# Gain computation for modulated RMS norms in layers where only the latent stream is normalised

A Trainium2 kernel in Tile, reviewed for correctness before it was run.

## The reference

~~~python
import jax, jax.numpy as jnp
from jax import lax
import numpy as np
D_MODEL = 1024
BATCH = 1
SEQ = 512
DEPTH = 4
CTX_LEN = 256
GRID_W = 64
N_MIXERS = 3
WIDTH = D_MODEL
POOL_WINDOWS = (2, 4, 8, 16)
N_POOL_GROUPS = 4
POOL_GROUP = WIDTH // N_POOL_GROUPS
HEAD_DIM = 64
N_HEADS = WIDTH // HEAD_DIM
WIN_ROWS_MAX = 8
WIN_COLS = 16
CONV_WIDTH = 3
EPS = 1e-6
N_POOL_LAYERS = (DEPTH + 2) // 3
N_NA_LAYERS = (DEPTH + 1) // 3
N_CONV_LAYERS = DEPTH // 3
def _rmsnorm(x, g):
    xf = x.astype(jnp.float32)
    y = xf * lax.rsqrt(jnp.mean(xf * xf, axis=-1, keepdims=True) + EPS)
    return (y * g.astype(jnp.float32)).astype(x.dtype)
def _modulation(cond, w, b):
    m = jax.nn.silu(cond) @ w + b
    return jnp.split(m, 3, axis=-1)
def _centred_mean(u, w):
    b_, l_, c_ = u.shape
    cs = jnp.concatenate([jnp.zeros((b_, 1, c_), jnp.float32),
                          jnp.cumsum(u.astype(jnp.float32), axis=1)], axis=1)
    t = jnp.arange(l_)
    lo = jnp.clip(t - w // 2, 0, l_)
    hi = jnp.clip(t + w // 2, 0, l_)
    cnt = (hi - lo).astype(jnp.float32)
    return ((cs[:, hi] - cs[:, lo]) / cnt[None, :, None]).astype(u.dtype)
def _pool_mixer(h, w_in, w_grp, scale, w_out):
    u, g = jnp.split(h @ w_in, 2, axis=-1)
    b_, l_, _ = u.shape
    ug = u.reshape(b_, l_, N_POOL_GROUPS, POOL_GROUP)
    pooled = jnp.stack([_centred_mean(ug[:, :, i], w) for i, w in enumerate(POOL_WINDOWS)], axis=2)
    mixed = jnp.einsum('blgc,gcd->blgd', pooled - ug, w_grp).reshape(b_, l_, WIDTH)
    return (mixed * scale * jax.nn.silu(g)) @ w_out
def _dwconv3(y, w, b):
    out = lax.conv_general_dilated(y, w[:, None, :], window_strides=(1,), padding=((1, 1),),
                                   dimension_numbers=('NWC', 'WIO', 'NWC'),
                                   feature_group_count=WIDTH)
    return out + b
def _conv_mixer(h, w_in, conv_w, conv_b, w_out):
    bg, cg, v, g = jnp.split(h @ w_in, 4, axis=-1)
    y = bg * _dwconv3(cg * v, conv_w, conv_b)
    return (y * jax.nn.silu(g)) @ w_out
def _na_mixer(h, hc, w_in, rpb, w_out, need_ctx_out):
    b_, l_, _ = h.shape
    rows = l_ // GRID_W
    wr = min(WIN_ROWS_MAX, rows)
    q, k, v, g = jnp.split(h @ w_in, 4, axis=-1)
    q = q.reshape(b_, rows, GRID_W, N_HEADS, HEAD_DIM) * HEAD_DIM ** -0.5
    k = k.reshape(b_, rows, GRID_W, N_HEADS, HEAD_DIM)
    v = v.reshape(b_, rows, GRID_W, N_HEADS, HEAD_DIM)
    if need_ctx_out:
        qc, kc, vc, gc = jnp.split(hc @ w_in, 4, axis=-1)
    else:
        kc, vc = jnp.split(hc @ w_in[:, WIDTH:3 * WIDTH], 2, axis=-1)
    n_ctx = hc.shape[1]
    kc = kc.reshape(b_, n_ctx, N_HEADS, HEAD_DIM)
    vc = vc.reshape(b_, n_ctx, N_HEADS, HEAD_DIM)
    r = jnp.arange(rows)
    row_idx = jnp.clip(r - wr // 2, 0, rows - wr)[:, None] + jnp.arange(wr)[None, :]
    col = jnp.arange(GRID_W)
    col_idx = jnp.clip(col - WIN_COLS // 2, 0, GRID_W - WIN_COLS)[:, None] + jnp.arange(WIN_COLS)[None, :]
    sel = jax.nn.one_hot(col_idx, GRID_W, dtype=h.dtype)
    kb = k[:, row_idx]
    vb = v[:, row_idx]
    s_blk = jnp.einsum('brqhd,brikhd->bhrqik', q, kb)
    s_loc = jnp.einsum('bhrqik,qjk->bhrqij', s_blk, sel).astype(jnp.float32)
    dr_idx = row_idx - r[:, None] + WIN_ROWS_MAX - 1
    dc_idx = col_idx - col[:, None] + WIN_COLS - 1
    bias = rpb[:, dr_idx[:, None, :, None], dc_idx[None, :, None, :]].astype(jnp.float32)
    s_loc = s_loc + bias[None]
    s_ctx = jnp.einsum('brqhd,bchd->bhrqc', q, kc).astype(jnp.float32)
    n_loc = wr * WIN_COLS
    logits = jnp.concatenate([s_loc.reshape(b_, N_HEADS, rows, GRID_W, n_loc), s_ctx], axis=-1)
    p = jax.nn.softmax(logits, axis=-1).astype(v.dtype)
    p_loc = p[..., :n_loc].reshape(b_, N_HEADS, rows, GRID_W, wr, WIN_COLS)
    p_ctx = p[..., n_loc:]
    p_blk = jnp.einsum('bhrqij,qjk->bhrqik', p_loc, sel)
    o = jnp.einsum('bhrqik,brikhd->brqhd', p_blk, vb) + jnp.einsum('bhrqc,bchd->brqhd', p_ctx, vc)
    y = (o.reshape(b_, l_, WIDTH) * jax.nn.silu(g)) @ w_out
    yc = None
    if need_ctx_out:
        qc = qc.reshape(b_, n_ctx, N_HEADS, HEAD_DIM) * HEAD_DIM ** -0.5
        sc = jnp.einsum('bqhd,bkhd->bhqk', qc, kc).astype(jnp.float32)
        pc = jax.nn.softmax(sc, axis=-1).astype(vc.dtype)
        oc = jnp.einsum('bhqk,bkhd->bqhd', pc, vc).reshape(b_, n_ctx, WIDTH)
        yc = (oc * jax.nn.silu(gc)) @ w_out
    return y, yc
def first_inputs(seed: int = 0) -> dict:
    key = jax.random.key(seed)
    ks = jax.random.split(key, 20)
    nrm = jax.random.normal
    d, w = D_MODEL, WIDTH
    return {
        "x": nrm(ks[0], (BATCH, SEQ, d), jnp.float32),
        "c": nrm(ks[1], (BATCH, d), jnp.float32),
        "ctx": nrm(ks[2], (BATCH, CTX_LEN, d), jnp.float32),
        "c_ctx": nrm(ks[3], (d,), jnp.float32),
        "norm_g": 1.0 + 0.02 * nrm(ks[4], (DEPTH, d), jnp.float32),
        "ada_w": 0.5 * d ** -0.5 * nrm(ks[5], (DEPTH, d, 3 * d), jnp.float32),
        "ada_b": 0.01 * nrm(ks[6], (DEPTH, 3 * d), jnp.float32),
        "pool_w_in": d ** -0.5 * nrm(ks[7], (N_POOL_LAYERS, d, 2 * w), jnp.float32),
        "pool_w_grp": POOL_GROUP ** -0.5 * nrm(ks[8], (N_POOL_LAYERS, N_POOL_GROUPS, POOL_GROUP, POOL_GROUP), jnp.float32),
        "pool_scale": 1.0 + 0.1 * nrm(ks[9], (N_POOL_LAYERS, w), jnp.float32),
        "pool_w_out": w ** -0.5 * nrm(ks[10], (N_POOL_LAYERS, w, d), jnp.float32),
        "na_w_in": d ** -0.5 * nrm(ks[11], (N_NA_LAYERS, d, 4 * w), jnp.float32),
        "na_rpb": 0.1 * nrm(ks[12], (N_NA_LAYERS, N_HEADS, 2 * WIN_ROWS_MAX - 1, 2 * WIN_COLS - 1), jnp.float32),
        "na_w_out": w ** -0.5 * nrm(ks[13], (N_NA_LAYERS, w, d), jnp.float32),
        "conv_w_in": d ** -0.5 * nrm(ks[14], (N_CONV_LAYERS, d, 4 * w), jnp.float32),
        "conv_dw": CONV_WIDTH ** -0.5 * nrm(ks[15], (N_CONV_LAYERS, CONV_WIDTH, w), jnp.float32),
        "conv_db": 0.01 * nrm(ks[16], (N_CONV_LAYERS, w), jnp.float32),
        "conv_w_out": w ** -0.5 * nrm(ks[17], (N_CONV_LAYERS, w, d), jnp.float32),
        "final_g": 1.0 + 0.02 * nrm(ks[18], (d,), jnp.float32),
    }
def first_block(x, c, ctx, c_ctx, norm_g, ada_w, ada_b, pool_w_in, pool_w_grp, pool_scale, pool_w_out,
              na_w_in, na_rpb, na_w_out, conv_w_in, conv_dw, conv_db, conv_w_out, final_g):
    last_ctx_reader = max([i for i in range(DEPTH) if i % N_MIXERS == 1], default=-1)
    for i in range(DEPTH):
        kind, j = i % N_MIXERS, i // N_MIXERS
        update_ctx = i < last_ctx_reader
        shift, scale, gate = _modulation(c, ada_w[i], ada_b[i])
        hx = _rmsnorm(x, norm_g[i]) * (1.0 + scale[:, None]) + shift[:, None]
        if kind == 1 or update_ctx:
            cshift, cscale, cgate = _modulation(c_ctx, ada_w[i], ada_b[i])
            hc = _rmsnorm(ctx, norm_g[i]) * (1.0 + cscale) + cshift
        if kind == 0:
            yx = _pool_mixer(hx, pool_w_in[j], pool_w_grp[j], pool_scale[j], pool_w_out[j])
            if update_ctx:
                yc = _pool_mixer(hc, pool_w_in[j], pool_w_grp[j], pool_scale[j], pool_w_out[j])
        elif kind == 1:
            yx, yc = _na_mixer(hx, hc, na_w_in[j], na_rpb[j], na_w_out[j], update_ctx)
        else:
            yx = _conv_mixer(hx, conv_w_in[j], conv_dw[j], conv_db[j], conv_w_out[j])
            if update_ctx:
                yc = _conv_mixer(hc, conv_w_in[j], conv_dw[j], conv_db[j], conv_w_out[j])
        x = x + gate[:, None] * yx
        if update_ctx:
            ctx = ctx + cgate * yc
    return _rmsnorm(x, final_g)
DEPTH_2 = 2
AXIS_DIM = HEAD_DIM // 2
ATTN_WIDTH = D_MODEL // 2
N_Q_HEADS = ATTN_WIDTH // HEAD_DIM
N_KV_HEADS = N_Q_HEADS // 4
KV_WIDTH = N_KV_HEADS * HEAD_DIM
FOURIER_WIDTH = D_MODEL // 4
FOURIER_GROUP = 64
N_FOURIER_GROUPS = FOURIER_WIDTH // FOURIER_GROUP
GMLP_WIDTH = D_MODEL // 4
GMLP_HEAD = 64
N_GMLP_HEADS = GMLP_WIDTH // GMLP_HEAD
CHUNK = 128
Q_BLOCK = 128
MIX_WIDTH = ATTN_WIDTH + FOURIER_WIDTH + GMLP_WIDTH
IN_WIDTH = ATTN_WIDTH + 2 * KV_WIDTH + FOURIER_WIDTH + 2 * GMLP_WIDTH
SPLITS = [ATTN_WIDTH, ATTN_WIDTH + KV_WIDTH, ATTN_WIDTH + 2 * KV_WIDTH,
          ATTN_WIDTH + 2 * KV_WIDTH + FOURIER_WIDTH,
          ATTN_WIDTH + 2 * KV_WIDTH + FOURIER_WIDTH + GMLP_WIDTH]
D_FF = 4 * D_MODEL
ROPE_THETA = 10000.0
def rms_norm(x, g):
    xf = x.astype(jnp.float32)
    y = xf * lax.rsqrt(jnp.mean(xf * xf, axis=-1, keepdims=True) + EPS)
    return (y * g.astype(jnp.float32)).astype(x.dtype)
def modulate(h, shift, scale):
    return h * (1 + scale) + shift
def adaln(cond, w, b):
    return jnp.split(jax.nn.silu(cond) @ w + b, 6, axis=-1)
def axial_rope_tables(n, dtype):
    rows = n // GRID_W
    row = jnp.repeat(jnp.arange(rows, dtype=jnp.float32), GRID_W)
    col = jnp.tile(jnp.arange(GRID_W, dtype=jnp.float32), rows)
    inv = ROPE_THETA ** (-jnp.arange(0, AXIS_DIM, 2, dtype=jnp.float32) / AXIS_DIM)
    ar = (row[:, None] * inv)[:, None, :]
    ac = (col[:, None] * inv)[:, None, :]
    return tuple(t.astype(dtype) for t in (jnp.cos(ar), jnp.sin(ar), jnp.cos(ac), jnp.sin(ac)))
def rope_1d(x, cos, sin):
    x1, x2 = jnp.split(x, 2, axis=-1)
    return jnp.concatenate([x1 * cos - x2 * sin, x1 * sin + x2 * cos], axis=-1)
def apply_axial_rope(x, tabs):
    cr, sr, cc, sc = tabs
    xr, xc = jnp.split(x, 2, axis=-1)
    return jnp.concatenate([rope_1d(xr, cr, sr), rope_1d(xc, cc, sc)], axis=-1)
def heads(t, h):
    return t.reshape(t.shape[0], t.shape[1], h, HEAD_DIM)
def attend(q, k, v):
    s = jnp.einsum('bqkgd,btkd->bkgqt', q, k).astype(jnp.float32) * (HEAD_DIM ** -0.5)
    p = jax.nn.softmax(s, axis=-1).astype(v.dtype)
    return jnp.einsum('bkgqt,btkd->bqkgd', p, v)
def latent_attention(q, k, v):
    b, s, hq, d = q.shape
    g = hq // N_KV_HEADS
    nblk = s // Q_BLOCK
    qb = q.reshape(b, nblk, Q_BLOCK, N_KV_HEADS, g, d).transpose(1, 0, 2, 3, 4, 5)
    out = lax.map(lambda qblk: attend(qblk, k, v), qb)
    return out.transpose(1, 0, 2, 3, 4, 5).reshape(b, s, hq * d)
def context_attention(q, k, v):
    b, n, hq, d = q.shape
    g = hq // N_KV_HEADS
    return attend(q.reshape(b, n, N_KV_HEADS, g, d), k, v).reshape(b, n, hq * d)
def fourier_mix(f):
    b, n, _ = f.shape
    fg = f.astype(jnp.float32).reshape(b, n, N_FOURIER_GROUPS, FOURIER_GROUP)
    y = jnp.fft.fft2(fg, axes=(1, 3), norm='ortho').real
    return y.reshape(b, n, FOURIER_WIDTH).astype(f.dtype)
def chunk_spatial_gate(u, v, v_g, w_s, b_s):
    b, n, _ = u.shape
    u = jax.nn.gelu(u)
    vh = jax.nn.gelu(v).reshape(b, n // CHUNK, CHUNK, N_GMLP_HEADS, GMLP_HEAD)
    vh = rms_norm(vh, v_g.reshape(N_GMLP_HEADS, GMLP_HEAD))
    sp = jnp.einsum('hpq,bcqhd->bcphd', w_s, vh) + b_s.T[None, None, :, :, None]
    return u * sp.reshape(b, n, GMLP_WIDTH)
def squared_relu_mlp(h, w1, w2):
    return jnp.square(jax.nn.relu(h @ w1)) @ w2
def layer(x, ctx, c, c_ctx, w_ada, b_ada, g1, g2, w_in, q_g, k_g, v_g, w_s, b_s, w_out, w1, w2, update_ctx):
    sh1, sc1, gt1, sh2, sc2, gt2 = [m[:, None, :] for m in adaln(c, w_ada, b_ada)]
    csh1, csc1, cgt1, csh2, csc2, cgt2 = adaln(c_ctx, w_ada, b_ada)
    px = modulate(rms_norm(x, g1), sh1, sc1) @ w_in
    pc = modulate(rms_norm(ctx, g1), csh1, csc1) @ w_in
    qx, kx, vx, fx, ux, gvx = jnp.split(px, SPLITS, axis=-1)
    qc, kc, vc, fc, uc, gvc = jnp.split(pc, SPLITS, axis=-1)
    tabs = axial_rope_tables(x.shape[1], x.dtype)
    qx = apply_axial_rope(rms_norm(heads(qx, N_Q_HEADS), q_g), tabs)
    kx = apply_axial_rope(rms_norm(heads(kx, N_KV_HEADS), k_g), tabs)
    kc = rms_norm(heads(kc, N_KV_HEADS), k_g)
    vx = heads(vx, N_KV_HEADS)
    vc = heads(vc, N_KV_HEADS)
    k_all = jnp.concatenate([kc, kx], axis=1)
    v_all = jnp.concatenate([vc, vx], axis=1)
    mix_x = jnp.concatenate([latent_attention(qx, k_all, v_all),
                             fourier_mix(fx),
                             chunk_spatial_gate(ux, gvx, v_g, w_s, b_s)], axis=-1) @ w_out
    x = x + gt1 * mix_x
    x = x + gt2 * squared_relu_mlp(modulate(rms_norm(x, g2), sh2, sc2), w1, w2)
    if update_ctx:
        qc = rms_norm(heads(qc, N_Q_HEADS), q_g)
        mix_c = jnp.concatenate([context_attention(qc, kc, vc),
                                 fourier_mix(fc),
                                 chunk_spatial_gate(uc, gvc, v_g, w_s, b_s)], axis=-1) @ w_out
        ctx = ctx + cgt1 * mix_c
        ctx = ctx + cgt2 * squared_relu_mlp(modulate(rms_norm(ctx, g2), csh2, csc2), w1, w2)
    return x, ctx
def second_inputs(seed: int = 0) -> dict:
    key = jax.random.key(seed)
    ks = jax.random.split(key, 17)
    f32 = jnp.float32
    n = lambda k, s: jax.random.normal(k, s, dtype=f32)
    return {
        'x': n(ks[0], (BATCH, SEQ, D_MODEL)),
        'c': n(ks[1], (BATCH, D_MODEL)),
        'ctx': n(ks[2], (BATCH, CTX_LEN, D_MODEL)),
        'c_ctx': n(ks[3], (D_MODEL,)),
        'w_ada': n(ks[4], (DEPTH_2, D_MODEL, 6 * D_MODEL)) * (0.5 * D_MODEL ** -0.5),
        'b_ada': n(ks[5], (DEPTH_2, 6 * D_MODEL)) * 0.01,
        'norm1_g': 1.0 + 0.02 * n(ks[6], (DEPTH_2, D_MODEL)),
        'norm2_g': 1.0 + 0.02 * n(ks[7], (DEPTH_2, D_MODEL)),
        'w_in': n(ks[8], (DEPTH_2, D_MODEL, IN_WIDTH)) * D_MODEL ** -0.5,
        'q_norm_g': 1.0 + 0.02 * n(ks[9], (DEPTH_2, HEAD_DIM)),
        'k_norm_g': 1.0 + 0.02 * n(ks[10], (DEPTH_2, HEAD_DIM)),
        'gmlp_v_g': 1.0 + 0.02 * n(ks[11], (DEPTH_2, GMLP_WIDTH)),
        'w_spatial': n(ks[12], (DEPTH_2, N_GMLP_HEADS, CHUNK, CHUNK)) * CHUNK ** -0.5,
        'b_spatial': n(ks[13], (DEPTH_2, N_GMLP_HEADS, CHUNK)) * 0.02,
        'w_out': n(ks[14], (DEPTH_2, MIX_WIDTH, D_MODEL)) * MIX_WIDTH ** -0.5,
        'w_mlp1': n(ks[15], (DEPTH_2, D_MODEL, D_FF)) * D_MODEL ** -0.5,
        'w_mlp2': n(ks[16], (DEPTH_2, D_FF, D_MODEL)) * D_FF ** -0.5,
    }
def second_block(x, c, ctx, c_ctx, w_ada, b_ada, norm1_g, norm2_g, w_in, q_norm_g, k_norm_g, gmlp_v_g,
              w_spatial, b_spatial, w_out, w_mlp1, w_mlp2):
    for l in range(DEPTH_2):
        x, ctx = layer(x, ctx, c, c_ctx, w_ada[l], b_ada[l], norm1_g[l], norm2_g[l], w_in[l],
                       q_norm_g[l], k_norm_g[l], gmlp_v_g[l], w_spatial[l], b_spatial[l], w_out[l],
                       w_mlp1[l], w_mlp2[l], l < DEPTH_2 - 1)
    return x
def setup_inputs(seed=0):
    out = dict(first_inputs(seed))
    for name, value in second_inputs(seed + 1).items():
        if name != "x":
            out[name + "_2"] = value
    return out
def reference(
    x, c, ctx, c_ctx, norm_g, ada_w, ada_b, pool_w_in, pool_w_grp, pool_scale, pool_w_out,
    na_w_in, na_rpb, na_w_out, conv_w_in, conv_dw, conv_db, conv_w_out, final_g, c_2, ctx_2,
    c_ctx_2, w_ada_2, b_ada_2, norm1_g_2, norm2_g_2, w_in_2, q_norm_g_2, k_norm_g_2, gmlp_v_g_2,
    w_spatial_2, b_spatial_2, w_out_2, w_mlp1_2, w_mlp2_2,
):
    x = first_block(
        x, c, ctx, c_ctx, norm_g, ada_w, ada_b, pool_w_in, pool_w_grp, pool_scale, pool_w_out,
        na_w_in, na_rpb, na_w_out, conv_w_in, conv_dw, conv_db, conv_w_out, final_g,
    )
    return second_block(
        x, c_2, ctx_2, c_ctx_2, w_ada_2, b_ada_2, norm1_g_2, norm2_g_2, w_in_2, q_norm_g_2,
        k_norm_g_2, gmlp_v_g_2, w_spatial_2, b_spatial_2, w_out_2, w_mlp1_2, w_mlp2_2,
    )
_drawn_inputs = setup_inputs
def setup_inputs(seed=0):
    import zlib
    import numpy as np
    out = dict(_drawn_inputs(seed))
    spreads = {}
    factors = {'ctx': 2.821,
     'norm_g': 4.098,
     'ada_b': 3.607,
     'na_rpb': 8.0,
     'conv_db': 8.0,
     'final_g': 2.781,
     'ctx_2': 5.621,
     'norm1_g_2': 8.0,
     'norm2_g_2': 4.55,
     'q_norm_g_2': 8.0,
     'k_norm_g_2': 8.0,
     'gmlp_v_g_2': 8.0,
     'b_spatial_2': 8.0}
    for name, (base, spread) in spreads.items():
        noise = np.random.default_rng([zlib.crc32(name.encode()), seed]).standard_normal(out[name].shape)
        drawn = base * np.exp(spread * noise) if base else spread * noise
        out[name] = __import__('jax').numpy.asarray(drawn.astype(out[name].dtype))
    for name, factor in factors.items():
        out[name] = (out[name] * factor).astype(out[name].dtype)
    return out
~~~

## The kernel before

This version read memory that it had not written, or went out of bounds:

~~~text
RuntimeError: Attempt to read data for sbuf tensor arena_61 (id: 6) accessed memory that's partially uninitialized
~~~

Parts that the change does not touch are left out, as marked.

~~~python
import numpy as np
import concourse.bacc as bacc
import concourse.bass as bass
import concourse.tile as tile
from concourse import bass_utils, mybir
F32 = mybir.dt.float32
F32R = mybir.dt.float32r
BF16 = mybir.dt.bfloat16
AF = mybir.ActivationFunctionType
ALU = mybir.AluOpType
AX = mybir.AxisListType
D = 1024
SX = 512
SC = 256
EPS = 1e-6
NEG = -3e38
PCOL = {}
_n = 0
for _name, _w in (
    ("norm_g", 32), ("final_g", 8), ("pool_scale", 16), ("conv_dw", 24), ("conv_db", 8),
    ("norm1", 16), ("norm2", 16), ("c", 8), ("c_ctx", 8),
    ("ada_b", 96), ("b_ada_2", 96),
# ... lines 23 to 25 left out
NPAR = _n
IDENT, ONES, SEL, EDGE, PAR = 0, 128, 256, 260, 324
MOD = PAR + NPAR
GT = MOD + 384
SMALL = GT + 64
XB = 1472
CB = XB + 8 * SX
WR = CB + 8 * SC
NW = 3
ADS = WR + NW * 1024
JUNK = ADS + 1024
FB = JUNK + 256
FTOT = FB + 5760
NSMALL = XB - SMALL
WH, WL = 0, NW * 1024
RB = 2 * NW * 1024
RTOT = RB + 29312
class Kern:
# ... lines 44 to 80 left out
    def touch(self, b, n):
        self.clock += 1
        for i in range(b, b + n):
            self.stamp[i] = self.clock
    def par(self, name, i=0, n=1):
        o = PAR + PCOL[name] + i
        return self.A[:, o:o + n]
# ... lines 88 to 122 left out
    def split(self, h, lo, src):
        nc = self.nc
        nc.scalar.activation(out=h, in_=src, func=AF.Copy)
        nc.vector.tensor_tensor(out=lo, in0=src, in1=h.bitcast(F32), op=ALU.subtract)
    def mod(self, slot):
        return self.s(MOD + (0, 48, 96, 144, 192, 288)[slot], 48 if slot < 4 else 96).rearrange(
            "p (t c) -> p t c", c=2)
    def ada_cond(self, half, conds):
        nc = self.nc
        for i, c in enumerate(conds):
            v = self.s(ADS + i * 512, 512)
            nc.sync.dma_start(v, self.I["cond"][c:c + 1, half * 512:(half + 1) * 512].to_broadcast([128, 512]))
            nc.scalar.activation(out=v, in_=v, func=AF.Silu)
    def ada(self, src, half, pair, slot, bias, off, nctx):
        nc = self.nc
        raw = self.raw()
        nc.sync.dma_start(raw, src[half, pair])
        m = self.mod(slot)
        for e in range(2):
            t = 2 * pair + e
            w = raw[:, e * 512:(e + 1) * 512]
            for c in reversed(range(2 if t < nctx else 1)):
                o = w if c == 0 else self.s(JUNK, 256).bitcast(BF16)
                init = self.par(bias, off + t) if half == 0 else m[:, t, c:c + 1]
                nc.vector.tensor_tensor_reduce(out=o, in0=w, in1=self.s(ADS + c * 512, 512), scale=1.0, scalar=init,
                                               op0=ALU.mult, op1=ALU.add, accum_out=m[:, t, c:c + 1])
    def plan(self, layers, pairs=None, conds=(0, 1)):
        for half in range(2):
# ... lines 151 to 155 left out
                    self.queue.append(lambda half=half, src=src, p=p, i=i, bias=bias, off=off, nctx=nctx:
                                      self.ada(src, half, p, i, bias, off, nctx))
    def fill(self, sites=1):
        if self.sites > 0:
            n = -(-len(self.queue) // self.sites)
            self.sites -= 1
            for _ in range(n):
                self.queue.pop(0)()
    def flush(self):
        while self.queue:
            self.queue.pop(0)()
    def ada_first(self):
        nc = self.nc
        cs = self.s(ADS, 256).rearrange("p (k m) -> p k m", m=32)
        nc.vector.memset(cs, 0.0)
        for i, c in enumerate(("c", "c_ctx")):
            nc.scalar.activation(out=cs[:, :, i:i + 1], in_=self.par(c, 0, 8).unsqueeze(2), func=AF.Silu)
        m = self.mod(0)
        for chunk in range(6):
            pb = self.ps(1)
            for q in range(4):
                raw = self.raw()
                nc.sync.dma_start(raw, self.I["ada_first"][chunk, q])
                for kk in range(2):
                    k = 2 * q + kk
                    g = k % 4
                    nc.tensor.matmul(pb[32 * g:32 * g + 32, :], lhsT=self.s(ADS + k * 32, 32),
                                     rhs=raw[:, kk * 512:(kk + 1) * 512], start=k < 4, stop=k >= 4)
            ev = self.s(ADS + 256 + chunk % 2 * 512, 512)
            nc.vector.tensor_copy(ev, pb)
            pt = self.ps(1)
            for c in range(4):
                nc.tensor.transpose(pt[:, c * 128:(c + 1) * 128], ev[:, c * 128:(c + 1) * 128], self.s(IDENT, 128))
            t0 = (chunk * 2, chunk * 2 + 8) if chunk < 4 else (chunk * 4, chunk * 4 + 2)
            for e in range(2):
                mm = m[:, t0[e]:t0[e] + 2, :]
                nc.vector.reduce_sum(out=mm, in_=pt[:, e * 256:(e + 1) * 256].rearrange(
                    "p (t g x) -> p t x g", g=4, x=32)[:, :, 0:2, :], axis=AX.X)
                nc.vector.tensor_tensor(out=mm, in0=mm, in1=self.par("ada_b", t0[e], 2).unsqueeze(2).to_broadcast(
                    [128, 2, 2]), op=ALU.add)
    def sumsq(self, k, src, acc, lo, hi, tmp, last=8):
        nc = self.nc
        if k == 0:
            nc.scalar.activation(out=acc[:, lo:hi], in_=src, func=AF.Square)
            return
        nc.scalar.activation(out=tmp[:, lo:hi], in_=src, func=AF.Square)
        eng = nc.vector if k == 7 else nc.gpsimd
        eng.tensor_tensor(out=acc[:, lo:hi], in0=acc[:, lo:hi], in1=tmp[:, lo:hi], op=ALU.add)
    def tok_sums(self, acc, nt):
        nc = self.nc
        ps = self.ps((nt + 3) // 4)
        for i in range(nt):
            nc.tensor.transpose(ps[:, i * 128:(i + 1) * 128], acc[:, i * 128:(i + 1) * 128], self.s(IDENT, 128))
        v = self.small(nt)
        nc.vector.reduce_sum(out=v, in_=ps[:, 0:nt * 128].rearrange("p (t f) -> p t f", f=128), axis=AX.X)
        return v
    def rsqrt(self, src, n, scale=1.0 / D, eps=EPS):
        nc = self.nc
        v = self.small(n)
        r, t = self.small(n), self.small(n)
        nc.vector.tensor_scalar(out=v, in0=src, scalar1=scale, scalar2=eps, op0=ALU.mult, op1=ALU.add)
        nc.scalar.activation(out=r, in_=v, func=AF.Sqrt)
        nc.vector.reciprocal(r, r)
        nc.vector.tensor_tensor(out=t, in0=r, in1=r, op=ALU.mult)
        nc.vector.tensor_tensor(out=t, in0=t, in1=v, op=ALU.mult)
        nc.vector.tensor_scalar(out=t, in0=t, scalar1=-0.5, scalar2=1.5, op0=ALU.mult, op1=ALU.add)
        nc.vector.tensor_tensor(out=r, in0=r, in1=t, op=ALU.mult)
        return r
    def bcast_tok(self, r, nt):
        nb = (nt + 3) // 4
        b = self.banks(nb)
        self.locked |= set(range(b, b + nb))
        ps = self.P[:, b * 512:(b + nb) * 512]
        for i in range(nt):
            self.nc.tensor.transpose(ps[:, i * 128:(i + 1) * 128], r[:, i:i + 1].to_broadcast([128, 128]),
                                     self.s(IDENT, 128))
        return ps, b, nb
    def unlock(self, b, nb):
        self.locked -= set(range(b, b + nb))
        self.touch(b, nb)
    def gains(self, name, i, slot, sc):
        nc = self.nc
        self.gc = (getattr(self, "gc", -1) + 1) % 4
        g = self.s(GT + self.gc * 16, 16).rearrange("p (k c) -> p k c", c=2)
        nc.vector.scalar_tensor_tensor(
            out=g, in0=self.mod(slot)[:, sc:sc + 8, :], scalar=1.0,
            in1=self.par(name, i, 8).unsqueeze(2).to_broadcast([128, 8, 2]), op0=ALU.add, op1=ALU.mult)
        return g
    def modulated(self, k, src, R, lo, hi, G, sh, cond, h, perm=False, sub=True):
        nc = self.nc
        hh, hl = h[k]
        t = self.s(FB + k % 2 * 768 + lo, hi - lo)
        if perm:
            nc.vector.scalar_tensor_tensor(
                out=t.rearrange("p (c r) -> p r c", r=8), in0=src.rearrange("p (r c) -> p r c", r=8),
                scalar=G[:, k, cond:cond + 1], in1=R[:, lo:hi].rearrange("p (r c) -> p r c", r=8),
                op0=ALU.mult, op1=ALU.mult)
        else:
            nc.vector.scalar_tensor_tensor(out=t, in0=src, scalar=G[:, k, cond:cond + 1], in1=R[:, lo:hi],
                                           op0=ALU.mult, op1=ALU.mult)
        s = self.mod(sh[0])[:, sh[1] + k, cond:cond + 1]
        nc.scalar.activation(out=hh[:, lo:hi], in_=t, func=AF.Identity, bias=s)
        nc.vector.scalar_tensor_tensor(out=hl[:, lo:hi], in0=t, scalar=s, in1=hh.bitcast(F32)[:, lo:hi],
                                       op0=ALU.add, op1=ALU.subtract)
    def pairs(self, base, n, width):
        return [(self.r(base + 2 * i * width, width), self.r(base + (2 * i + 1) * width, width))
                for i in range(n)]
    def X(self, k):
        return self.s(XB + k * SX, SX)
    def C(self, k):
        return self.s(CB + k * SC, SC)
    def scratch(self):
        b = FTOT - 3 * 768
        return self.s(b, 768), self.s(b + 768, 768), self.s(b + 1536, 768)
    def finish_norm(self, T, G, sh, hw=768, perm=False, nx=True):
        acc, t0, t1 = self.scratch()
        nt = T // 128
        sums = self.tok_sums(acc, nt)
        r = self.rsqrt(sums, nt)
        R, b, nb = self.bcast_tok(r, nt)
        h = self.pairs(RB, 8, hw)
        for k in range(8):
            self.modulated(k, self.X(k), R, 0, 512, G, sh, 0, h, perm)
            if T > 512:
                self.modulated(k, self.C(k), R, 512, 768, G, sh, 1, h)
        self.unlock(b, nb)
        return h
    def square_all(self, k, T):
        acc, t0, t1 = self.scratch()
        t = (t0, t1)[k % 2]
        nc = self.nc
        if k == 0:
            nc.scalar.activation(out=acc[:, 0:512], in_=self.X(k), func=AF.Square)
            if T > 512:
                nc.scalar.activation(out=acc[:, 512:768], in_=self.C(k), func=AF.Square)
            return
        nc.scalar.activation(out=t[:, 0:512], in_=self.X(k), func=AF.Square)
        if T > 512:
            nc.scalar.activation(out=t[:, 512:768], in_=self.C(k), func=AF.Square)
        eng = nc.vector if k == 7 else nc.gpsimd
        eng.tensor_tensor(out=acc[:, 0:T], in0=acc[:, 0:T], in1=t[:, 0:T], op=ALU.add)
    def residual(self, k, ps, slot, gt, T):
        nc = self.nc
        m = self.mod(slot)
        nc.vector.scalar_tensor_tensor(out=self.X(k), in0=ps[:, 0:512], scalar=m[:, gt + k, 0:1], in1=self.X(k),
                                       op0=ALU.mult, op1=ALU.add)
        if T > 512:
            nc.vector.scalar_tensor_tensor(out=self.C(k), in0=ps[:, 512:768], scalar=m[:, gt + k, 1:2],
                                           in1=self.C(k), op0=ALU.mult, op1=ALU.add)
    def pool_layer(self, j, h, T, slot, after):
        nc, I = self.nc, self.I
        rn = [(0, 512)] + ([(512, 768)] if T > 512 else [])
        m = self.pairs(RB + 16 * 768, 8, 768)
        d = self.pairs(RB + 32 * 768, 2, 784)
        PW = 800
        base = FB
        ub = [self.s(base + i * PW, PW) for i in range(2)]
        base += 2 * PW
        sb = [self.s(base + i * PW, PW) for i in range(2)]
        base += 2 * PW
        sg = [self.s(base + i * 768, 768) for i in range(2)]
        end = 8 + 512 + 16 + 256 + 8 if T > 512 else 528
        for u in ub:
            nc.gpsimd.memset(u[:, 0:8], 0.0)
            nc.gpsimd.memset(u[:, 520:536 if T > 512 else 528], 0.0)
            if T > 512:
                nc.gpsimd.memset(u[:, 792:800], 0.0)
        order = [3, 2, 1, 0]
        sgc = 0
        for gi in order:
            w = 2 << gi
            for e in range(2):
# ... lines 328 to 334 left out
                for lv in range(gi + 1):
                    dst = sb[lv % 2]
                    if lv == 0:
                        lo, hi = 1, end
                        nc.gpsimd.tensor_tensor(out=dst[:, lo:hi], in0=src[:, lo - 1:hi - 1], in1=src[:, lo:hi],
                                                op=ALU.add)
                    else:
                        q = 1 << (lv - 1)
                        lo, hi = lo + q, hi - q
                        nc.gpsimd.tensor_tensor(out=dst[:, lo:hi], in0=src[:, lo - q:hi - q],
                                                in1=src[:, lo + q:hi + q], op=ALU.add)
                    src = dst
                ed = self.s(EDGE + gi * 16, 16).rearrange("p (a b) -> p a b", b=8)
# ... lines 348 to 363 left out
            for e in range(2):
# ... lines 365 to 373 left out
                nc.vector.scalar_tensor_tensor(out=sgs[e][:, 0:T], in0=ps[:, 0:T],
                                               scalar=self.par("pool_scale", j * 8 + t), in1=sgs[e][:, 0:T],
                                               op0=ALU.mult, op1=ALU.mult)
                self.split(mh[:, 0:T], ml[:, 0:T], sgs[e][:, 0:T])
        korder = [2 * gi + e for gi in order for e in range(2)]
        for n in range(8):
            ps = self.proj(I["pool_out"][j, n], m, rn, korder)
            self.residual(n, ps, slot, 16, T)
            after(n)
    def na_layer(self, h, slot, after):
# ... lines 384 to 389 left out
        NP = 4
        Pb = [self.s(base + i * 512, 512) for i in range(NP)]
        NQ = 3
# ... lines 393 to 400 left out
        PT = [(self.r(base + i * 4096, 2048), self.r(base + i * 4096 + 2048, 2048)) for i in range(2)]
# ... lines 402 to 410 left out
        for pr in range(8):
# ... lines 412 to 428 left out
            QK = []
# ... lines 430 to 444 left out
            for e in range(2):
# ... lines 446 to 452 left out
                for b in range(4):
# ... lines 454 to 470 left out
                    nc.vector.tensor_tensor_reduce(
                        out=p.rearrange("p (v k) -> p v k", v=2), in0=ps.rearrange("p (v k) -> p v k", v=2),
                        in1=bias, scale=1.0, scalar=NEG, op0=ALU.add, op1=ALU.max, accum_out=st[:, 0:1])
                    nc.vector.tensor_scalar(out=st[:, 1:2], in0=st[:, 0:1], scalar1=-1.0, scalar2=None, op0=ALU.mult)
                    nc.scalar.activation(out=p, in_=p, func=AF.Exp, bias=st[:, 1:2], accum_out=st[:, 2:3])
                    nc.vector.reciprocal(st[:, 3:4], st[:, 2:3])
                    nc.gpsimd.tensor_scalar(out=p, in0=p, scalar1=st[:, 3:4], scalar2=0.0, op0=ALU.mult, op1=ALU.add)
                    tp = self.ps(1)
                    for c in range(4):
# ... lines 480 to 502 left out
                nc.scalar.activation(out=tmp[rs, :], in_=po[64:128, :], func=AF.Copy)
                nc.vector.tensor_tensor(out=tmp[rs, :], in0=po[0:64, :], in1=tmp[rs, :], op=ALU.add)
                nc.gpsimd.tensor_tensor(out=msg[pr][rs, :], in0=msg[pr][rs, :], in1=tmp[rs, :], op=ALU.mult)
        m = self.pairs(ptb, 8, 512)
        for k in range(8):
            self.split(m[k][0], m[k][1], msg[k])
        md = self.mod(slot)
        for n in range(8):
            ps = self.proj(I["na_out"][n], m, [rx])
            xv = self.X(n).rearrange("p (r c) -> p c r", r=8)
            for a, b, c0, c1 in ((0, 448, 8, 64), (448, 512, 0, 8)):
                nc.vector.scalar_tensor_tensor(out=xv[:, c0:c1, :], in0=ps[:, a:b].rearrange("p (c r) -> p c r", r=8),
                                               scalar=md[:, 16 + n, 0:1], in1=xv[:, c0:c1, :],
                                               op0=ALU.mult, op1=ALU.add)
            after(n)
    def conv_layer(self, h, slot, after):
        nc, I = self.nc, self.I
        rn = [(0, 512)]
# ... lines 521 to 529 left out
        for j in range(8):
# ... lines 531 to 534 left out
            nc.vector.tensor_tensor(out=cv[:, 1:513], in0=ps, in1=cg, op=ALU.mult)
            nc.scalar.activation(out=t, in_=cv[:, 0:512], func=AF.Identity, scale=self.par("conv_dw", j),
                                 bias=self.par("conv_db", j))
            for tap in (1, 2):
                nc.vector.scalar_tensor_tensor(out=t, in0=cv[:, tap:tap + 512], scalar=self.par("conv_dw", 8 * tap + j),
                                               in1=t, op0=ALU.mult, op1=ALU.add)
            ps = self.proj(I["conv_in"][24 + j], h, rn)
            nc.scalar.activation(out=sg, in_=ps, func=AF.Silu)
# ... lines 543 to 546 left out
        for n in range(8):
            ps = self.proj(I["conv_out"][n], m, rn)
            self.residual(n, ps, slot, 16, 512)
            after(n)
    def mix_layer(self, l, h, full, slot, after):
        nc, I = self.nc, self.I
        mm = nc.tensor.matmul
        T = 768 if full else 512
# ... lines 555 to 561 left out
        AB = [(self.r(ABb + 2 * i * 512, 512), self.r(ABb + (2 * i + 1) * 512, 512)) for i in range(6)]
        vhb = self.pairs(rw, 6, 256)
        QK = [self.s(FB + i * 640, 640) for i in range(6)]
# ... lines 565 to 603 left out
        VS = [self.r(vsb + i * 256, 256).rearrange("p (h x) -> p h x", h=2) for i in range(6)]
# ... lines 605 to 640 left out
        for t in range(nt):
            g = QK[t][:, 0:256].rearrange("p (h x) -> p h x", h=4)
            nc.vector.tensor_tensor(out=g, in0=g, in1=rg[:, 4 * t:4 * t + 4].unsqueeze(2).to_broadcast([128, 4, 64]),
                                    op=ALU.mult)
            nc.gpsimd.tensor_tensor(out=QK[t][:, 0:256], in0=QK[t][:, 0:256], in1=vg, op=ALU.mult)
            self.split(vhb[t][0], vhb[t][1], QK[t][:, 0:256])
        wh, wl = self.wload(I["w_sp"][l])
        for hp in range(2):
            for c2 in range(nt // 2):
# ... lines 650 to 659 left out
                for e in range(2):
                    rs = slice(64 * e, 64 * e + 64)
                    nc.vector.tensor_tensor(out=mlt[rs], in0=pv[rs, :, e, :],
                                            in1=bs[rs, hp:hp + 1, :].to_broadcast([64, 2, 128]), op=ALU.add)
                u = ug[hp][:, c2 * 256:(c2 + 1) * 256]
                nc.gpsimd.tensor_tensor(out=u, in0=u, in1=QK[2 * c2 + hp][:, 256:512], op=ALU.mult)
# ... lines 666 to 686 left out
        QT = [self.r(qtb + i * 768, 768) for i in range(8)]
        KT = [[self.r(ktb + (2 * i + s) * 768, 768) for s in range(2)] for i in range(2)]
        ident = self.s(IDENT, 128)
        for t in range(6):
# ... lines 691 to 694 left out
            nc.vector.tensor_tensor(out=v3, in0=v3,
                                    in1=rq[:, 10 * t + q0:10 * t + 10].unsqueeze(2).to_broadcast([128, nh, 64]),
                                    op=ALU.mult)
            for a, b, g in ((q0, 8, 0), (8, 10, 64)):
                if a < b:
                    vv = v3[:, a - q0:b - q0, :]
                    nc.gpsimd.tensor_tensor(out=vv, in0=vv, in1=qkg[:, g:g + 64].unsqueeze(1).to_broadcast(
                        [128, b - a, 64]), op=ALU.mult)
            if t < 4:
# ... lines 704 to 707 left out
                for s in range(2):
                    for y in range(2):
                        nc.vector.tensor_tensor(out=b4[:, :, y, s, :], in0=v4[:, :, y, 1 - s, :],
                                                in1=sn[:, y, s, :].unsqueeze(1).to_broadcast([128, 10, 16]),
                                                op=ALU.mult)
                nc.gpsimd.tensor_tensor(out=v3, in0=v3, in1=rope[:, t, 0:1, :].to_broadcast([128, 10, 64]),
                                        op=ALU.mult)
                nc.vector.tensor_tensor(out=v, in0=v, in1=b, op=ALU.add)
            qs = qsb + t % 2 * 1536
            QS = self.r(qs, 1024).rearrange("p (h s x) -> p h s x", s=2, x=64)
            KS = self.r(qs + 1024, 512).rearrange("p (s h d x) -> p s h d x", s=2, h=2, d=2)
            if nh == 10:
                qv = v3[:, 0:8, :]
                nc.scalar.activation(out=QS[:, :, 0, :], in_=qv, func=AF.Copy)
                nc.vector.tensor_tensor(out=QS[:, :, 1, :], in0=qv, in1=QS.bitcast(F32)[:, :, 0, :], op=ALU.subtract)
            kv = v3[:, nh - 2:nh, :].unsqueeze(2).to_broadcast([128, 2, 2, 64])
            nc.scalar.activation(out=KS[:, 0], in_=kv, func=AF.Copy)
            nc.vector.tensor_tensor(out=KS[:, 1], in0=kv, in1=KS.bitcast(F32)[:, 0], op=ALU.subtract)
# ... lines 726 to 753 left out
        for pr in range(4):
            for e in range(2):
# ... lines 756 to 759 left out
                for q0 in ((0, 256, 512) if full else (0, 256)):
# ... lines 761 to 766 left out
                    for b in range(2):
# ... lines 768 to 785 left out
                        nc.vector.reciprocal(st[:, 3:4], st[:, 2:3])
                        nc.gpsimd.tensor_scalar(out=p, in0=p, scalar1=st[:, 3:4], scalar2=0.0, op0=ALU.mult,
                                                op1=ALU.add)
                        tp = self.ps(2 if isx else 1)[:, 0:n * 128]
                        for i in range(n):
                            nc.tensor.transpose(tp[:, i * 128:(i + 1) * 128], p[:, i * 128:(i + 1) * 128], ident)
                        tv = tp.rearrange("p (k q) -> p k q", k=n)
                        nc.scalar.activation(out=pth[:, :, b * 128:(b + 1) * 128], in_=tv, func=AF.Copy)
                        nc.vector.tensor_tensor(out=ptl[:, :, b * 128:(b + 1) * 128], in0=tv,
                                                in1=pth.bitcast(F32)[:, :, b * 128:(b + 1) * 128], op=ALU.subtract)
                    po = self.ps(1)[:, 0:256]
                    for i, kt in enumerate(kts):
                        mm(po, lhsT=VS[kt][:, kv, :], rhs=pth[:, i, :], start=i == 0, stop=False)
                    for i, kt in enumerate(kts):
                        mm(po, lhsT=VS[kt][:, kv, :], rhs=ptl[:, i, :], start=False, stop=i == len(kts) - 1)
                    tmp = fold[hc % 2]
                    nc.scalar.activation(out=tmp[rs, :], in_=po[64:128, :], func=AF.Copy)
                    nc.vector.tensor_tensor(out=of[pr % 2][rs, q0:q0 + 256], in0=po[0:64, :], in1=tmp[rs, :],
                                            op=ALU.add)
            self.split(mixA[pr][0][:, 0:T], mixA[pr][1][:, 0:T], of[pr % 2][:, 0:T])
        act = mixA + mixFG
        for n in range(8):
            ps = self.proj(I["mix_out"][l, n], act, rn, [4, 5, 6, 7, 0, 1, 2, 3])
            self.residual(n, ps, slot, 16, T)
            after(n)
    def mlp(self, l, h, T, slot, after):
        nc, I = self.nc, self.I
        rn = [(0, 512)] + ([(512, 768)] if T > 512 else [])
        hid = self.pairs(RB + 16 * 768, 8, 768)
        tb = [self.s(FB + i * 768, 768) for i in range(4)]
        for c in range(4):
            for n in range(8):
                ps = self.proj(I["mlp1"][l, 8 * c + n], h, rn)
                t, t2 = tb[n % 2], tb[2 + n % 2]
                nc.scalar.activation(out=t[:, 0:T], in_=ps[:, 0:T], func=AF.Relu)
                hh, hl = hid[n]
                nc.gpsimd.tensor_tensor(out=t2[:, 0:T], in0=t[:, 0:T], in1=t[:, 0:T], op=ALU.mult)
                self.split(hh[:, 0:T], hl[:, 0:T], t2[:, 0:T])
            for n in range(8):
                ps = self.proj(I["mlp2"][l, c, n], hid, rn)
                self.residual(n, ps, slot, 40, T)
                if c == 3:
                    after(n)
    def checkpoint(self, name):
        if self.dbg is None or name not in self.dbg:
            return False
        for k in range(8):
            self.nc.sync.dma_start(self.dbg[name][:, k, 0:512], self.X(k))
            self.nc.sync.dma_start(self.dbg[name][:, k, 512:768], self.C(k))
        return self.stop == name
    def run(self):
        nc, tc, I = self.nc, self.tc, self.I
        self.A = self.sb.tile([128, FTOT], F32, name="arena")
        self.B = self.sb.tile([128, RTOT], F32R, name="operands")
        self.P = self.pp.tile([128, 8 * 512], F32, name="psum")
        for off, name in ((PAR, "params"), (IDENT, "ident"), (SEL, "sel"), (EDGE, "edge")):
            nc.sync.dma_start(self.s(off, I[name].shape[1]), I[name])
        nc.vector.memset(self.s(ONES, 128), 1.0)
        for k in range(0, 8, 2):
            nc.sync.dma_start(self.s(XB + k * SX, 2 * SX), I["xT"][:, k * SX:(k + 2) * SX])
        nc.sync.dma_start(self.s(CB, 8 * SC), I["ctxT"])
        self.queue = []
        self.sites = 0
        self.ada_first()
        for k in range(8):
            self.square_all(k, 768)
        h = self.finish_norm(768, self.gains("norm_g", 0, 0, 8), (0, 0))
        self.plan([(1, 16)], conds=(0, 1))
        self.sites = 22
        self.pool_layer(0, h, 768, 0, lambda n: self.square_all(n, 768))
        if self.checkpoint("L0"):
            return
        h = self.finish_norm(768, self.gains("norm_g", 8, 1, 8), (1, 0), perm=True)
        self.flush()
        self.plan([(2, 0), (3, 0)], conds=(0,))
        self.sites = 28
        self.na_layer(h, 1, lambda n: self.square_all(n, 512))
        if self.checkpoint("L1"):
            return
        nc.sync.dma_start(self.s(CB, 8 * SC), I["ctx2T"])
        h = self.finish_norm(512, self.gains("norm_g", 16, 2, 8), (2, 0))
        self.flush()
        self.plan([(4, 48)], range(12), conds=(2, 3))
        self.sites = 38
        self.conv_layer(h, 2, lambda n: self.square_all(n, 512))
        if self.checkpoint("L2"):
            return
        h = self.finish_norm(512, self.gains("norm_g", 24, 3, 8), (3, 0))
        self.flush()
        self.plan([(4, 48)], range(12, 24), conds=(2, 3))
        self.sites = 24
        acc, t0, t1 = self.scratch()
        acc2 = self.s(FTOT - 4 * 768, 768)
        def after3(n):
            x = self.X(n)
            self.sumsq(n, x, acc, 0, 512, t0)
            nc.scalar.activation(out=x, in_=x, func=AF.Copy, scale=self.par("final_g", n))
            self.sumsq(n, x, acc2, 0, 512, t1)
        self.pool_layer(1, h, 512, 3, after3)
        self.flush()
        r1 = self.rsqrt(self.tok_sums(acc, 4), 4)
        s2 = self.tok_sums(acc2, 4)
        rr = self.small(8)
        nc.vector.tensor_tensor(out=rr[:, 0:4], in0=r1, in1=r1, op=ALU.mult)
        nc.vector.tensor_tensor(out=rr[:, 4:8], in0=s2, in1=rr[:, 0:4], op=ALU.mult)
        r2 = self.rsqrt(rr[:, 4:8], 4)
        nc.vector.tensor_tensor(out=r2, in0=r2, in1=r1, op=ALU.mult)
        for k in range(8):
            self.sumsq(k, self.C(k), acc, 512, 768, self.s(FTOT - 5 * 768, 768))
        rc = self.rsqrt(self.tok_sums(acc[:, 512:768], 2), 2)
        r6 = self.small(6)
        nc.vector.tensor_copy(r6[:, 0:4], r2)
        nc.vector.tensor_copy(r6[:, 4:6], rc)
        R, b, nb = self.bcast_tok(r6, 6)
        R1, b1, nb1 = self.bcast_tok(r1, 4)
        h = self.pairs(RB, 8, 768)
        G = self.gains("norm1", 0, 4, 8)
        for k in range(8):
            self.modulated(k, self.X(k), R, 0, 512, G, (4, 0), 0, h)
            self.modulated(k, self.C(k), R, 512, 768, G, (4, 0), 1, h)
        for k in range(8):
            nc.vector.tensor_tensor(out=self.X(k), in0=self.X(k), in1=R1[:, 0:512], op=ALU.mult)
        self.unlock(b, nb)
        self.unlock(b1, nb1)
        if self.checkpoint("L3"):
            return
        self.mix_layer(0, h, True, 4, lambda n: self.square_all(n, 768))
        if self.checkpoint("M0"):
            return
        h = self.finish_norm(768, self.gains("norm2", 0, 4, 32), (4, 24))
        self.plan([(5, 16)], conds=(2, 3))
        self.sites = 56
        self.mlp(0, h, 768, 4, lambda n: self.square_all(n, 768))
        if self.checkpoint("L4"):
            return
        self.flush()
        h = self.finish_norm(768, self.gains("norm1", 8, 5, 8), (5, 0))
        self.mix_layer(1, h, False, 5, lambda n: self.square_all(n, 512))
        if self.checkpoint("M1"):
            return
        h = self.finish_norm(512, self.gains("norm2", 8, 5, 32), (5, 24))
        self.mlp(1, h, 512, 5, lambda n: nc.sync.dma_start(
            self.out[:, n * SX:(n + 1) * SX], self.X(n)))
def build(tc, I, out, dbg=None, stop=None):
    kern = Kern(tc, I, out, dbg, stop)
    with tc.tile_pool(name="arena", bufs=1) as sb, \
            tc.tile_pool(name="psum", bufs=1, space=bass.MemoryType.PSUM) as pp:
        kern.sb, kern.pp = sb, pp
        kern.run()
def feat(x):
    T = x.shape[0]
    return np.ascontiguousarray(x.T.reshape(8, 128, T).transpose(1, 0, 2).reshape(128, 8 * T))
def blocks(w):
    n = w.shape[1] // 128
    return np.ascontiguousarray(w.reshape(8, 128, n, 128).transpose(2, 1, 0, 3).reshape(n, 128, 1024))
def slabs(w, ncol, kper):
    n = w.shape[1] // ncol
    return np.ascontiguousarray(
        w.reshape(8 // kper, kper, 128, n, ncol).transpose(3, 0, 2, 1, 4).reshape(n, 8 // kper, 128, kper * ncol))
def turned(w):
    n = w.shape[1] // 256
    return np.ascontiguousarray(w.T.reshape(n, 2, 128, 2, 512).transpose(3, 0, 2, 1, 4).reshape(2, n, 128, 1024))
def cols(v):
    return np.ascontiguousarray(v.reshape(-1, 128).T)
def na_bias(rpb):
    out = np.full((16, 128, 2, 256), NEG, np.float32)
    for case in range(2):
        qi = np.arange(128)
        if case == 0:
            t = qi + 64
            keys = np.arange(256)
        else:
            t = (qi + 448) % 512
            keys = np.r_[0:128, 384:512]
        qc, qr = (t // 8)[:, None], (t % 8)[:, None]
        kc, kr = (keys // 8)[None, :], (keys % 8)[None, :]
        lo = np.clip(qc - 8, 0, 48)
        ok = (kc >= lo) & (kc < lo + 16)
        dr = np.broadcast_to(kr - qr + 7, ok.shape)
        dc = kc - qc + 15
        qq, kk = np.nonzero(ok)
        out[:, qq, case, kk] = rpb[:, dr[qq, kk], dc[qq, kk]]
    return np.ascontiguousarray(out.reshape(16, 128, 512))
def constants():
    c = {}
    c["ident"] = np.eye(128, dtype=np.float32)
    sel = np.zeros((128, 2), np.float32)
    sel[0::32, 0] = 1
    sel[1::32, 1] = 1
    c["sel"] = sel
    edge = np.ones((4, 16), np.float64)
    for g in range(4):
        w = 2 << g
        for i in range(8):
            edge[g, i] = w / min(i + w // 2, w)
            edge[g, 8 + i] = w / min(8 - i + w // 2, w)
    c["edge"] = np.ascontiguousarray(np.broadcast_to(edge.reshape(1, 64), (128, 64)).astype(np.float32))
    t = np.arange(512)
    inv = 10000.0 ** (-np.arange(0, 32, 2) / 32)
    ar, ac = (t // 64)[:, None] * inv, (t % 64)[:, None] * inv
    cs = np.concatenate([np.cos(ar), np.cos(ar), np.cos(ac), np.cos(ac)], 1)
    sn = np.concatenate([-np.sin(ar), np.sin(ar), -np.sin(ac), np.sin(ac)], 1)
    rp = np.stack([cs, sn], 1).reshape(4, 128, 128).transpose(1, 0, 2)
    c["rope"] = np.ascontiguousarray(rp.reshape(128, 512).astype(np.float32))
    def tab(n):
        i = np.arange(n)
        a = 2 * np.pi * ((i[:, None] * i[None, :]) % n) / n
        return np.cos(a) / np.sqrt(n), np.sin(a) / np.sqrt(n)
    c64, s64 = tab(64)
    z = np.zeros((64, 64))
    c["dft64"] = np.ascontiguousarray(
        np.concatenate([np.block([[c64, z], [z, c64]]), np.block([[s64, z], [z, s64]])], 1).astype(np.float32))
    for n in (512, 256):
        cn, sn = tab(n)
        c[f"dft{n}"] = np.ascontiguousarray(
            np.concatenate([cn, -sn], 1).reshape(n // 128, 128, 2 * n).astype(np.float32))
    return c
def layout(**a):
    a = {k: np.asarray(v) for k, v in a.items()}
    o = constants()
    o["xT"] = feat(a["x"][0])
    o["ctxT"] = feat(a["ctx"][0])
    o["ctx2T"] = feat(a["ctx_2"][0])
    par = {
        "norm_g": a["norm_g"], "final_g": a["final_g"], "pool_scale": a["pool_scale"], "conv_dw": a["conv_dw"],
        "conv_db": a["conv_db"], "norm1": a["norm1_g_2"], "norm2": a["norm2_g_2"], "c": a["c"], "c_ctx": a["c_ctx"],
        "ada_b": a["ada_b"], "b_ada_2": a["b_ada_2"],
    }
    o["params"] = np.ascontiguousarray(np.concatenate([cols(par[k]) for k in PCOL], 1))
    w = a["ada_w"][0]
    o["ada_first"] = slabs(np.concatenate(
# ... lines 1017 to 1044 left out
def kernel(**inputs):
    arrays = layout(**inputs)
    nc = bacc.Bacc("TRN2", target_bir_lowering=False, num_devices=1)
    I = {n: nc.dram_tensor(n, v.shape, F32, kind="ExternalInput").ap() for n, v in arrays.items()}
    out = nc.dram_tensor("outT", (128, 8 * SX), F32, kind="ExternalOutput").ap()
# ... lines 1050 to 1055 left out
~~~

## The change

The kernel runs two diffusion blocks as one program. It computes the adaLN modulation columns on VectorE in the background and skips the context-condition column where no layer consumes it. The change gives `gains` a count `n` of condition columns, so that the three norms applied to the 512 latent tokens alone form `(1 + scale) * g` for the latent condition only. All other norms keep both columns.

~~~diff
--- before.py
+++ after.py
@@ -232,15 +232,15 @@
         return ps, b, nb
     def unlock(self, b, nb):
         self.locked -= set(range(b, b + nb))
         self.touch(b, nb)
-    def gains(self, name, i, slot, sc):
+    def gains(self, name, i, slot, sc, n=2):
         nc = self.nc
         self.gc = (getattr(self, "gc", -1) + 1) % 4
         g = self.s(GT + self.gc * 16, 16).rearrange("p (k c) -> p k c", c=2)
         nc.vector.scalar_tensor_tensor(
-            out=g, in0=self.mod(slot)[:, sc:sc + 8, :], scalar=1.0,
-            in1=self.par(name, i, 8).unsqueeze(2).to_broadcast([128, 8, 2]), op0=ALU.add, op1=ALU.mult)
+            out=g[:, :, 0:n], in0=self.mod(slot)[:, sc:sc + 8, 0:n], scalar=1.0,
+            in1=self.par(name, i, 8).unsqueeze(2).to_broadcast([128, 8, n]), op0=ALU.add, op1=ALU.mult)
         return g
     def modulated(self, k, src, R, lo, hi, G, sh, cond, h, perm=False, sub=True):
         nc = self.nc
         hh, hl = h[k]
@@ -862,16 +862,16 @@
         self.na_layer(h, 1, lambda n: self.square_all(n, 512))
         if self.checkpoint("L1"):
             return
         nc.sync.dma_start(self.s(CB, 8 * SC), I["ctx2T"])
-        h = self.finish_norm(512, self.gains("norm_g", 16, 2, 8), (2, 0))
+        h = self.finish_norm(512, self.gains("norm_g", 16, 2, 8, 1), (2, 0))
         self.flush()
         self.plan([(4, 48)], range(12), conds=(2, 3))
         self.sites = 38
         self.conv_layer(h, 2, lambda n: self.square_all(n, 512))
         if self.checkpoint("L2"):
             return
-        h = self.finish_norm(512, self.gains("norm_g", 24, 3, 8), (3, 0))
+        h = self.finish_norm(512, self.gains("norm_g", 24, 3, 8, 1), (3, 0))
         self.flush()
         self.plan([(4, 48)], range(12, 24), conds=(2, 3))
         self.sites = 24
         acc, t0, t1 = self.scratch()
@@ -922,9 +922,9 @@
         h = self.finish_norm(768, self.gains("norm1", 8, 5, 8), (5, 0))
         self.mix_layer(1, h, False, 5, lambda n: self.square_all(n, 512))
         if self.checkpoint("M1"):
             return
-        h = self.finish_norm(512, self.gains("norm2", 8, 5, 32), (5, 24))
+        h = self.finish_norm(512, self.gains("norm2", 8, 5, 32, 1), (5, 24))
         self.mlp(1, h, 512, 5, lambda n: nc.sync.dma_start(
             self.out[:, n * SX:(n + 1) * SX], self.X(n)))
 def build(tc, I, out, dbg=None, stop=None):
     kern = Kern(tc, I, out, dbg, stop)
~~~

## The check

The check is the build for the chip, then a run in the instruction-level simulator with its race detector on. The run must end, and the outputs must be finite and agree with the reference within bounds. The ways it can end:

A. it passes
B. a data race: two accesses to the same memory (SBUF, PSUM or DRAM) that nothing orders, a PSUM bank conflict among them
C. a semaphore race: a wait that different increments can meet, or an increment or clear that is not ordered with a wait and can change what the wait sees
D. deadlock or hang: instructions wait on each other for ever, whether the build finds the cycle, the simulator stops, or the run times out
E. NaN or inf turns up in an output or on the way
F. wrong values: finite, but they differ from the reference by more than the check allows
G. a read of memory that was never written or still holds another tile's data, or an access out of bounds
H. the build refuses the kernel: no space, an operand or instruction that the hardware rules do not allow, or a check of the builder such as low-precision accumulation
I. the chip stops the program with an error

## The review, before the run

**Modulation columns, writer against reader.** This is the highest risk and the subject of the change. `ada` writes column 1 only where `t < nctx`, by `reversed(range(2 if t < nctx else 1))`.

- Slot 0 comes from `ada_first`. Chunks 0 to 3 give tiles 0-15 and chunks 4 and 5 give 16-23, both conditions each.
- Slot 1 is planned as `(1, 16)`. The gain reads tiles 8-15 and the shift reads 0-7, both columns written. `na_layer` reads the gate with `0:1` only.
- Slots 2 and 3 are planned as `(2, 0), (3, 0)`, so column 1 never exists. The old `gains` read `[:, 8:16, :]` there, which fits the reported partly uninitialised read. With `n=1` it reads column 0 only.
- Slot 4 is planned as `(4, 48)` over pairs 0-11 and then 12-23, so all 48 tiles get both columns.
- Slot 5 is planned as `(5, 16)`. `norm1` reads tiles 0-15 with both columns, which is covered. `norm2` at tiles 32-39 has column 0 only and now passes `1`.

**Readers of the unwritten half of `g`.** `modulated` reads `G[:, k, cond:cond + 1]`. `finish_norm` calls it with `cond` 1 only under `if T > 512`, and all three changed sites pass 512. `residual` guards its `1:2` column the same way. `mix_layer(1, h, False, 5, ...)` uses T = 512 for its residual.

**Shapes.** With `n=1`, output and `in0` are [128, 8, 1]. `in1` is an unsqueezed [128, 8, 1] broadcast to itself. With the default `n=2` the instruction is unchanged.

**Background queue.** `fill` pops `ceil(len/sites)`, never more than the queue holds.
- Gains for slots 1 and 2 are read before the following `flush()`, so the pool and attention layers must reach enough fill sites.
- Slots 2 and 3 share one plan during attention. Another `flush()` before the conv layer completes slot 3.
- Slot 4 is flushed after `pool_layer(1, ...)`, and slot 5 before its first gain.
- The fill calls are in omitted lines. The site counts 22 and 28 look consistent with the visible projection counts.

**Scratch overlap.**
- Pool buffers end at FB+4736 and the accumulator starts at FB+3456. The squares start in `after(n)`, once `sgs` has been split into `m`.
- `acc2` is FB+2688..3456 and the context temporary FB+1920..2688, both free by then.
- MLP buffers end at FB+3072, below the accumulator.
- NPAR sums to 328, so the small region is 1100..1472 with no overlap.

**Ordering and PSUM.** Arena, operands and PSUM are tracked tiles with no hand-written semaphores, so program order is kept on every overlap. R and R1 take three locked banks until `unlock`. `ada_first` starts four accumulation groups in four separate quadrants of one bank. The Trainium skill, "PSUM — Partial Sum Buffer", says a starting matmul clears the written bits only over its bank and the quadrants it writes, so the groups do not disturb each other.

**Numerics.**
- `turned` matches `ada`: half, pair, partition, then two 512-wide rows. Half 0 starts from the bias and half 1 from the partial sum.
- The layer-3 fold holds: `r2` is built from `s2 * r1^2` and multiplied by `r1`, and X is scaled by R1 only after the `modulated` calls.
- Conv taps read offsets 0, 1 and 2 of a buffer filled at 1..513, matching padding of one.
- With q and k gains of about 8, logits spread by about 64. The hi/lo splits of Q, K, P and V keep all product terms.

**Least trust.** The mixing layer deserves the least trust: much of it is omitted, and the earlier run apparently stopped before it. A norm over 60 columns in the `full=False` case could touch query columns that were never produced, though this ring has likely been written before. The conv border columns 0 and 513 are also set in omitted lines.

Chances: A 0.68, B 0.03, C 0.01, D 0.02, E 0.02, F 0.12, G 0.09, H 0.02, I 0.01.

Forecast: A

## The result

The version passed the check.

## Why

Two runs are shown. The version before stopped with "Attempt to read data for sbuf tensor arena_61 (id: 6) accessed memory that's partially uninitialized". The version after passed, and the code differs only in `gains` and three calls of it. Reads that the three narrowed calls no longer make therefore caused the stop. The message gives no column, so which call it named first is not stated. In code order the first is `self.gains("norm_g", 16, 2, 8)`.

**Modulation columns.** `ada` fills condition column 1 only for `t < nctx`, through `for c in reversed(range(2 if t < nctx else 1))`.
- Slots 2 and 3 are planned as `[(2, 0), (3, 0)]`, so their column 1 is never written. The old `in0=self.mod(slot)[:, sc:sc + 8, :]` read it, for tiles 8-15.
- Slot 5 is planned as `[(5, 16)]`, so tiles 32-39 hold column 0 only. The old norm2 call of the second layer read both columns there.
- These are the three sites that now pass `1`. Every other call reads tiles written for both conditions: slot 0 from `ada_first`, slot 1 with 16 tiles, slot 4 with 48, and slot 5 below tile 16.

A change at two of the three sites only would have left a read of the same kind (not run).

**The unwritten half of `g`.** The four `g` buffers rotate. Counting the eight `gains` calls in `run`, numbers 3 and 7 use buffer 2, and numbers 4 and 8 use buffer 3. Calls 3, 4 and 8 are the narrow ones, so column 1 of buffer 3 is never written in the whole program. That is harmless because `modulated` reads `G[:, k, cond:cond + 1]`, and `finish_norm` passes `cond` 1 only under `if T > 512`. All three sites pass 512. Passing `1` where T is 768 would make `modulated` read a column of `g` that is unwritten or, in a buffer that an earlier norm filled for both conditions, still holds that norm's gains (not run).

**Shift and gate.** The shift is read as `[:, sh[1] + k, cond:cond + 1]`, one column only. `residual` reads `m[:, gt + k, 1:2]` only under `if T > 512`, and `na_layer` reads `0:1`.

**Order inside `ada`.** Condition 0 overwrites the weights in place (`o = w if c == 0`). `reversed` lets condition 1 read them first. Forward order would give condition 1 products of products, which are wrong values (not run).

**The queue.** The gains of slots 1 and 2 come before the `flush()` that would complete their plan; slot 3 is completed by the `flush()` before the conv layer, ahead of its gains. Half 0 starts from the bias and half 1 adds to the column. For slots 1 and 2, too few `fill` calls could therefore leave a finite half sum and not only an unwritten column. The pass says the result was right, but the calls stand in omitted lines and cannot be counted.

**PSUM in `ada_first`.** Four accumulation groups are open in one bank, each on its own 32 partitions by `pb[32 * g:32 * g + 32, :]`. The Trainium skill, "PSUM — Partial Sum Buffer", says a starting matmul clears written bits only in the quadrants it writes. Four groups opened in turn like these in one quadrant would lose partial sums (not run).

The evidence does not give the error margin. Nor is a run with fewer of the three narrowings shown.

## On a chip

A simulator pass does not settle the last bits of `Exp`, `Silu` and `Sqrt` on a chip: the Trainium skill, "ScalarE: Activation LUTs", measures `Exp` off by up to 165 ULP, and nothing shown says whether the simulator follows that. The code sharpens `Sqrt` with a correction step in `rsqrt`, but `Exp` and `Silu` are used as they come, and no chip run is shown.

## The review in hindsight

The forecast was right. The deciding step was the table of slots: the review set the tiles and columns written against those the gains read, for slot 1 also the shift and gate, and found the old two-column read unwritten in slots 2 and 3 and at tiles 32-39 of slot 5. It then closed the opposite danger, a read of the half of `g` that is no longer written, with the line `if T > 512`.

It did not count the rotation of the `g` buffers. That count shows that column 1 of one buffer is never written, so the guard on T is the only protection there. It quoted `reversed` in `ada` but did not discuss the order, on which the condition 1 sums depend.

The unwritten reads that the review still named as possible lay in the mixing layer and, by its remark on the conv border columns, in the conv layer, both partly in lines left out. The run shows no such read there.

## What to carry to other kernels

When producers skip part of a table, list for every consumer which columns were written and which the instruction reads, not only which values matter later. In the failing run here an unwritten column was refused although no later step used the value computed from it. After narrowing a producer, follow every reader of its output, because the part that is no longer written becomes the next possible bad read, or a stale one where a buffer is reused. Check every call for the same mismatch, not only the first one a tool can report.
